# A change to a kernel

A Trainium2 kernel in Tile for eight cores. Each change is traced through the code before it is run; then its result is given, and at the end why.

## The inputs

From the reference program:

~~~python
D_MODEL = 1024
BATCH = 1
SEQ = 2048
DEPTH = 1
HEAD_DIM = 64
D_MIX = D_MODEL
D_RWKV = D_MIX // 2
D_FOX = D_MIX - D_RWKV
H_RWKV = D_RWKV // HEAD_DIM
H_FOX = D_FOX // HEAD_DIM
DECAY_LORA = 64
AAA_LORA = 64
Q_BLOCK = 128
NORM_EPS = 1e-6
GN_EPS = 64e-5
RW_COLS = 3 * D_RWKV + DECAY_LORA + AAA_LORA
FOX_COLS = 3 * D_FOX + H_FOX
GATE_COLS = D_MIX
D_IN_PROJ = RW_COLS + FOX_COLS + GATE_COLS
kernel_name = "hymba_rwkv7_fox_hybrid"
_first_inputs = setup_float32
_narrow_inputs = setup_float32
~~~

The reference program's inputs, by name, type and shape, before any split over the cores:

~~~text
x: bfloat16 [1, 2048, 1024]
norm_g: bfloat16 [1, 1024]
w_in: bfloat16 [1, 1024, 4232]
rw_mu: bfloat16 [1, 1664]
rw_w_up: bfloat16 [1, 64, 512]
rw_w0: bfloat16 [1, 512]
rw_a_up: bfloat16 [1, 64, 512]
rw_a0: bfloat16 [1, 512]
rw_k_k: bfloat16 [1, 512]
rw_k_a: bfloat16 [1, 512]
rw_r_k: bfloat16 [1, 8, 64]
rw_gn_g: bfloat16 [1, 512]
rw_gn_b: bfloat16 [1, 512]
fox_q_g: bfloat16 [1, 64]
fox_k_g: bfloat16 [1, 64]
fox_b_f: bfloat16 [1, 8]
w_out: bfloat16 [1, 1024, 1024]
final_g: bfloat16 [1024]
~~~

## The kernel

This version passes the check below. Parts that the changes do not touch are left out, as marked.

~~~python
import math
from itertools import zip_longest
import numpy as np
import ml_dtypes
import concourse.bass as bass
import concourse.tile as tile
from concourse import mybir
F32 = mybir.dt.float32
BF = mybir.dt.bfloat16
ACT = mybir.ActivationFunctionType
ALU = mybir.AluOpType
AX = mybir.AxisListType
GROUPS = [list(range(8))]
NEG = -1.0e30
def input_shard_spec():
    every = ("core_a", "core_b", "hbm")
    spec = {nm: (None, every) for nm in ("rw_w0", "rw_a0", "rw_k_k", "rw_k_a", "rw_gn_g", "rw_gn_b")}
    spec["rw_r_k"] = (None, every, None)
    spec["rw_w_up"] = (None, None, every)
    spec["rw_a_up"] = (None, None, every)
    return spec
def _constants():
    i = np.arange(128)
    eye = np.eye(128)
    same = (i[:, None] // 64) == (i[None, :] // 64)
    s = (i % 64)[:, None]
    t = np.arange(64)[None, :]
    cols = {}
    cols["ident"] = eye
    cols["mq"] = np.where(i[None, :] > i[:, None], NEG, 0.0)
    cols["mk"] = np.where(i[None, :] < i[:, None], NEG, 0.0)
    cols["ones"] = same * 1.0
    cols["swap"] = np.roll(eye, 64, axis=1)
# ... lines 34 to 38 left out
    def level(row, col, l):
        return ((row >> (l + 1)) == (col >> (l + 1))) & (((row >> l) & 1) == 1) & (((col >> l) & 1) == 0)
# ... lines 41 to 49 left out
def kernel(tc, ins, outs):
    nc = tc.nc
    out = outs[0]
    x = ins["x"]
    w_in = ins["w_in"]
    const_np, where = _constants()
    ncol = const_np.shape[1]
    ctab = nc.inline_tensor(const_np.astype(ml_dtypes.bfloat16), name="ctab")
    ftab_np = np.zeros((128, 144), np.float32)
    ftab_np[0:8, 0:8] = np.triu(np.ones((8, 8)), 1)
    ftab_np[0:8, 8:16] = 1.0
    i128 = np.arange(128)
    ftab_np[:, 16:144] = (i128[:, None] % 64) == (i128[None, :] % 64)
    ftab = nc.inline_tensor(ftab_np, name="ftab")
    WARM = 12
    mtab_np = np.ones((8, 4), np.float32)
    mtab_np[0, 0] = 0.0
    mtab = nc.inline_tensor(mtab_np, name="mtab")
    from contextlib import ExitStack
    with ExitStack() as es:
        cp = es.enter_context(tc.sbuf_pool(name="cp", bufs=1))
# ... lines 71 to 75 left out
        mid = tc.sbuf_pool(name="mid", bufs=1)
        mp_ = mid.__enter__()
        def T2(name):
            return mp_.tile([128, 1024], BF, name=name)
        early = tc.sbuf_pool(name="early", bufs=1)
        ep_ = early.__enter__()
        def PA(shape=(128, 512), dt=F32):
            return pa.tile(list(shape), dt, name="pa_t", tag="pa")
        def SC(shape=(128, 512), dt=F32):
            return psc.tile(list(shape), dt, name="ps_t", tag="ps")
        pid = nc.partition_id()
        idn = cp.tile([128, 128], BF, name="idn")
        consts = cp.tile([128, ncol - 128], BF, name="consts")
        def C(k):
            a, n = where[k]
            return idn[:] if k == "ident" else consts[:, a - 128:a - 128 + n]
        xa = ep_.tile([128, 2, 1024], BF, name="xa")
        xe = ep_.tile([4, 1024], BF, name="xe")
        def load_x(eng, j, q):
            eng.dma_start(out=xa[q * 64:q * 64 + 64, j, :], in_=x[0, bass.ds(pid * 64 + (j * 2 + q) * 512, 64), :])
        def load_xe(eng, b):
            eng.dma_start(out=xe[b:b + 1, :], in_=x[0, bass.ds(pid * 64 + (b * 512 - 1) if b else (pid * 64 + 511) & 511, 1), :])
        ngr = cp.tile([8, 128], BF, name="ngr")
        rows = cp.tile([12, 64], BF, name="rows")
        wl = ep_.tile([128, 8, 136], BF, name="wl")
        wv = w_in[0].rearrange("(k p) c -> p k c", p=128)
        wt = cp.tile([128, 8, 512], BF, name="wt")
        xm = cp.tile([4, 1], F32, name="xm")
        bfv = cp.tile([8, 1], BF, name="bfv")
        nc.scalar.preload_act_table_set("exp_and_others")
        nc.scalar.dma_start(out=idn[:], in_=ctab[:, 0:128])
        nc.sync.dma_start(out=ngr[:], in_=ins["norm_g"][0, :].rearrange("(k p) -> k p", p=128))
        load_x(nc.sync, 0, 0)
        load_x(nc.scalar, 0, 1)
        nc.sync.dma_start(out=wl[:, :, 0:128], in_=wv[:, :, 1536:1664])
        load_x(nc.scalar, 1, 0)
        load_x(nc.sync, 1, 1)
        nc.scalar.dma_start(out=wl[:, :, 128:136], in_=wv[:, :, 3200:3208])
        load_xe(nc.gpsimd, 0)
        load_xe(nc.gpsimd, 1)
        load_xe(nc.gpsimd, 2)
        load_xe(nc.gpsimd, 3)
        nc.sync.dma_start(out=xm[:], in_=mtab[bass.ds(pid, 1), :].rearrange("o (p c) -> (o p) c", c=1))
        nc.sync.dma_start(out=rows[3:5, :], in_=ins["rw_mu"][0, 1536:1664].rearrange("(i c) -> i c", i=2))
        nc.sync.dma_start(out=rows[0:3, :], in_=ins["rw_mu"][0, 0:1536].rearrange("(i c) -> i c", i=3)[:, bass.ds(pid * 64, 64)])
        for n, nm in enumerate(("rw_k_k", "rw_k_a", "rw_r_k", "rw_w0", "rw_a0", "fox_q_g", "fox_k_g")):
            src = ins[nm][0, :, :] if nm == "rw_r_k" else ins[nm][0:1, :]
            (nc.sync if n % 2 else nc.gpsimd).dma_start(out=rows[5 + n:6 + n, :], in_=src)
        nc.sync.dma_start(out=bfv[:], in_=ins["fox_b_f"][0, :].rearrange("(p o) -> p o", o=1))
        offs = [0, 512, 1024, 2688, 3208, 3720, 1664, 2176]
        def load_w(eng, s):
            eng.dma_start(out=wt[:, :, s * 64:s * 64 + 64], in_=wv[:, :, bass.ds(pid * 64 + offs[s], 64)])
        wup = cp.tile([128, 64], BF, name="wup")
        load_w(nc.sync, 1)
        nc.sync.dma_start(out=wup[0:64, :], in_=ins["rw_w_up"][0])
        nc.sync.dma_start(out=wup[64:128, :], in_=ins["rw_a_up"][0])
        load_w(nc.sync, 0)
        load_w(nc.sync, 2)
        nc.sync.dma_start(out=consts[:], in_=ctab[:, 128:])
        ft = cp.tile([128, 144], F32, name="ft")
        gnr = cp.tile([128, 2, 64], BF, name="gnr")
        eps6 = cp.tile([128, 5], F32, name="eps6")
        for i, v in enumerate((1e-6, 64e-5, -0.5, 10.0 * math.log(2.0), 1e-30)):
            nc.vector.memset(eps6[:, i:i + 1], v)
        qa = cp.tile([128, 2048], BF, name="qa")
        ka = cp.tile([128, 2048], BF, name="ka")
        pv = PA((128, 8), BF)
        nc.tensor.transpose(pv[:], ngr[:], C("ident")[0:8, 0:8])
        ng = cp.tile([128, 8], F32, name="ng")
        nc.vector.tensor_copy(ng[:], pv[:])
        ss = cp.tile([128, 3], F32, name="ss")
        rs = cp.tile([128, 3], F32, name="rs")
        rt = cp.tile([128, 3], F32, name="rt")
        own = [ep_.tile([128, 8, 128], BF, name="own%d" % b) for b in range(2)]
        own_l = ep_.tile([128, 2, 2, 64], BF, name="own_l")
        f_own = ep_.tile([8, 2, 2, 64], F32, name="f_own")
        hp = [hpb.tile([128, 8, 8, 128], BF, name="hp%d" % b, tag="hp%d" % b) for b in range(2)]
        hl = hpb.tile([128, 8, 2, 2, 64], BF, name="hl", tag="hl")
        f_all = cp.tile([8, 256], F32, name="f_all")
        bf32 = cp.tile([8, 1], F32, name="bf32")
        vec = cp.tile([128, 9], F32, name="vec")
        omu = cp.tile([128, 4], F32, name="omu")
        V = lambda i: vec[:, i:i + 1]
        he = ep_.tile([128, 8, 4], BF, name="he")
        pes = ep_.tile([128, 4], F32, name="pes")
        def norm_rows(n, src, i):
            sq = wk.tile([128, 1024], BF, name="sq", tag="sq", bufs=1)
            nc.scalar.activation(sq[0:n], src, ACT.Square, accum_out=ss[0:n, i:i + 1])
            nc.vector.tensor_scalar(rt[0:n, i:i + 1], ss[0:n, i:i + 1], 1.0 / 1024, 1e-6, ALU.mult, ALU.add)
            nc.gpsimd.tensor_tensor(rs[0:n, i:i + 1], rt[0:n, i:i + 1], eps6[0:n, 2:3], ALU.pow)
        def own_piece(j):
            norm_rows(128, xa[:, j, :], j)
            nc.vector.tensor_scalar_mul(xa[:, j, :], xa[:, j, :], rs[:, j:j + 1])
            for k0 in (0, 4):
                pt = PA((128, 4, 128), BF)
                for k in range(4):
                    nc.tensor.transpose(pt[:, k, :], xa[:, j, (k0 + k) * 128:(k0 + k + 1) * 128], C("ident"))
                nc.vector.tensor_tensor(own[j][:, k0:k0 + 4, :], pt[:], ng[:, k0:k0 + 4].unsqueeze(2).to_broadcast([128, 4, 128]), ALU.mult)
        low_done = []
        def own_low(j):
            pl = PA((128, 2, 64))
            for k in range(8):
                nc.tensor.matmul(pl[:], wl[:, k, 0:128], own[j][:, k, :], start=(k == 0), stop=(k == 7))
            lm = wk.tile([128, 2, 64], F32, name="lm", tag="lm", bufs=1)
            nc.scalar.activation(lm[:], pl[:], ACT.Copy, scale=omu[:, 3:4])
            nc.vector.scalar_tensor_tensor(lm[:, :, 1:64], pl[:, :, 0:63], V(3), lm[:, :, 1:64], ALU.mult, ALU.add)
            nc.vector.scalar_tensor_tensor(lm[:, :, 0], pes[:, 2 * j:2 * j + 2], V(3), lm[:, :, 0], ALU.mult, ALU.add)
            nc.scalar.activation(own_l[0:64, j], lm[0:64], ACT.Tanh)
            low_done.append(nc.vector.tensor_copy(own_l[64:128, j], lm[64:128]))
        def own_f(j):
            pf = PA((8, 128))
            for k in range(8):
                nc.tensor.matmul(pf[:], wl[:, k, 128:136], own[j][:, k, :], start=(k == 0), stop=(k == 7))
            nc.vector.tensor_scalar_add(f_own[:, j], pf[:].rearrange("p (q t) -> p q t", q=2), bf32[:])
        own_piece(0)
        norm_rows(4, xe[:], 2)
        nc.vector.tensor_mul(rs[0:4, 2:3], rs[0:4, 2:3], xm[:])
        nc.vector.tensor_scalar_mul(xe[:], xe[:], rs[0:4, 2:3])
        own_piece(1)
        pt = PA((128, 8, 4), BF)
        for k in range(8):
            nc.tensor.transpose(pt[:, k, :], xe[:, k * 128:(k + 1) * 128], C("ident")[0:4, 0:4])
        nc.vector.tensor_tensor(he[:], pt[:], ng[:].unsqueeze(2).to_broadcast([128, 8, 4]), ALU.mult)
        pv = PA((128, 12))
        for h in range(2):
            nc.tensor.matmul(pv[h * 64:h * 64 + 64, :], rows[0:12, :], C("ident")[0:12, 0:12], start=True, stop=True)
        nc.vector.tensor_copy(vec[0:64, 3:4], pv[0:64, 3:4])
        nc.vector.tensor_copy(vec[64:128, 3:4], pv[64:128, 4:5])
# ... lines 204 to 207 left out
        for k in range(8):
            nc.tensor.matmul(ple[:], wl[:, k, 0:128], he[:, k, :], start=(k == 0), stop=(k == 7))
        nc.vector.tensor_copy(pes[:], ple[:])
        own_low(0)
        own_low(1)
        nc.vector.tensor_copy(bf32[:], bfv[:])
        own_f(0)
        own_f(1)
        with tc.collective(replica_groups=GROUPS, shared_outs=[h[:] for h in hp] + [hl[:], f_all[:]], sems=4) as cc:
            def send(b):
                return cc.remote_dma_broadcast_einops(
                    hp[b][:].rearrange("p r k t -> p r (k t)"), own[b][:].rearrange("p k t -> p (k t)"),
                    remote_sem=cc.sems[b], repeat="R p c -> S p R c")
            trig = send(0)
            cc.remote_dma_broadcast_einops(
                hl[:].rearrange("p r j q t -> p r (j q t)"), own_l[:].rearrange("p j q t -> p (j q t)"),
                remote_sem=cc.sems[2], repeat="R p c -> S p R c")
            inc = cc.remote_dma_broadcast_einops(f_all[:], f_own[:].rearrange("p j q t -> p (j q t)"), remote_sem=cc.sems[3], rearrange="R S c -> S R c")
            send(1)
            cc.wait_inc(cc.sems[0], 16, acquire=[hp[0][:]])
            cc.wait_inc(cc.sems[2], 16, acquire=[hl[:]])
            cc.wait_inc(cc.sems[3], inc, acquire=[f_all[:]])
            cc.wait_inc(cc.sems[1], 16, acquire=[hp[1][:]])
        with tc.issue_after(low_done[-1].ins):
            load_w(nc.sync, 6)
            load_w(nc.scalar, 7)
            nc.sync.dma_start(out=ft[:], in_=ftab[:])
            load_w(nc.sync, 3)
            load_w(nc.scalar, 4)
            load_w(nc.sync, 5)
            nc.sync.dma_start(out=gnr[:, 0, :], in_=ins["rw_gn_g"][0, :].partition_broadcast(128))
            nc.sync.dma_start(out=gnr[:, 1, :], in_=ins["rw_gn_b"][0, :].partition_broadcast(128))
        hv = cp.tile([128, 9], F32, name="hv")
        nc.vector.tensor_scalar_mul(hv[:], vec[:], 0.5)
        oka = cp.tile([128, 1], F32, name="oka")
        nc.vector.tensor_scalar(oka[:], V(5), -0.5, 1.0, ALU.mult, ALU.add)
        gq = cp.tile([128, 1], F32, name="gq")
        nc.vector.tensor_copy(gq[64:128], pv[64:128, 11:12])
        nc.vector.tensor_scalar_mul(gq[0:64], pv[0:64, 10:11], 0.125)
        nc.vector.memset(qa[64:128, :], 0.0)
        nc.vector.memset(qa[64:67, :], 1.0)
        nc.vector.memset(ka[64:128, :], 0.0)
        nc.vector.memset(ka[64:70, :], 1.0)
        raw, mix = {}, {}
        for nm in ("r", "k", "v"):
            raw[nm] = mp_.tile([128, 2, 514], BF, name="raw_" + nm)
            nc.vector.memset(raw[nm][0:64, 0, 1:2], 0.0)
            mix[nm] = cp.tile([128, 1024], BF, name="mix_" + nm)
        vfs = cp.tile([128, 1024], BF, name="vfs")
        thw = mp_.tile([128, 16, 66], F32, name="thw")
        nc.vector.memset(thw[:, :, 0:2], 0.0)
        rst = mp_.tile([128, 8, 66], BF, name="rst")
# ... lines 260 to 262 left out
        cs = mp_.tile([128, 16, 66], F32, name="cs")
        ep = mp_.tile([128, 16, 66], BF, name="ep")
        em = mp_.tile([128, 16, 64], BF, name="em")
        ar = cp.tile([128, 2, 16, 64], BF, name="ar")
        nb = cp.tile([128, 16, 64], BF, name="nb")
        kt = cp.tile([128, 16, 64], BF, name="kt")
        rp = cp.tile([128, 16, 64], BF, name="rp")
        ect = cp.tile([128, 16], F32, name="ect")
        kp = cp.tile([128, 1024], BF, name="kp")
        rh = cp.tile([128, 16, 2, 64], BF, name="rh")
        nbt = cp.tile([128, 16, 64], BF, name="nbt")
        ktt = cp.tile([128, 16, 64], BF, name="ktt")
        vt = cp.tile([128, 16, 64], BF, name="vt")
        va = cp.tile([128, 16, 65], BF, name="va")
        nc.vector.memset(va[:, :, 64:65], 2.0)
        am = cp.tile([128, 16, 4, 64], BF, name="am")
        wu = cp.tile([128, 16, 2, 64], BF, name="wu")
        rpr = cp.tile([128, 16, 64], BF, name="rpr")
        pt_ = cp.tile([128, 16, 2, 64], BF, name="pt_")
        qq = cp.tile([128, 16, 64], BF, name="qq")
        H = cp.tile([128, 32, 64], BF, name="H")
        one8 = mp_.tile([8, 4, 64], F32, name="one8")
        nc.vector.memset(one8[:], 1.0)
        nc.vector.memset(one8[:, :, 0:1], 0.0)
        cex = cp.tile([8, 8], F32, name="cex")
        nc.vector.memset(cex[:], 0.0)
        with tc.issue_after(low_done[-1].ins):
            nc.gpsimd.memset(pt_[:], 0.0)
            nc.gpsimd.memset(H[:], 0.0)
        zt = cp.tile([128, 128], BF, name="zt")
        nc.vector.memset(zt[:], 0.0)
        lam = 0.5 * math.exp(-0.5)
        def proj2(s, j):
            p = PA()
            for k in range(8):
                for h in range(2):
                    nc.tensor.matmul(p[h * 64:h * 64 + 64, :], wt[:, k, s * 64:s * 64 + 64], hp[j][:, :, k, h * 64:h * 64 + 64], start=(k == 0), stop=(k == 7))
            return p
        qk = {}
        def projqk(b):
            p = SC()
            q = b % 2
            for k in range(8):
                nc.tensor.matmul(p[:], wt[:, k, 384:512], hp[b // 2][:, :, k, q * 64:q * 64 + 64], start=(k == 0), stop=(k == 7))
            s2 = wk.tile([128, 512], BF, name="s2", tag="b2")
            nc.scalar.activation(s2[:], p[:], ACT.Square)
            qk[b] = p, s2
        def qknorm(b):
            p, s2 = qk[b]
            pn = PA()
            nc.tensor.matmul(pn[:], C("ones"), s2[:], start=True, stop=True)
            ms = wk.tile([128, 512], F32, name="ms", tag="f4", bufs=4)
            nc.scalar.activation(ms[:], pn[:], ACT.Ln, scale=1.0 / 64, bias=eps6[:, 0:1])
            rn = wk.tile([128, 512], F32, name="rn", tag="f4", bufs=4)
            nc.scalar.activation(rn[:], ms[:], ACT.Exp, scale=-0.5)
            bs = slice(b * 512, (b + 1) * 512)
            nc.vector.scalar_tensor_tensor(qa[0:64, bs], p[0:64, :], gq[0:64], rn[0:64, :], ALU.mult, ALU.mult)
            nc.vector.scalar_tensor_tensor(ka[0:64, bs], p[64:128, :], gq[64:128], rn[64:128, :], ALU.mult, ALU.mult)
        def projraw(nm, s, j):
            p = proj2(s, j)
            rw_ = raw[nm]
            nc.scalar.copy(rw_[:, j, 2:514], p[:])
            ms_ = mix[nm][:, j * 512:(j + 1) * 512]
            nc.vector.tensor_scalar_mul(ms_, rw_[:, j, 2:514], omu[:, s:s + 1])
            nc.vector.tensor_copy(rw_[64:128, j, 1:2], rw_[0:64, j, 513:514])
            if j:
                nc.vector.tensor_copy(rw_[0:64, 1, 1:2], rw_[64:128, 0, 513:514])
            nc.vector.scalar_tensor_tensor(ms_, rw_[:, j, 1:513], V(s), ms_, ALU.mult, ALU.add)
        def projv(j):
            p = proj2(3, j)
            nc.scalar.copy(vfs[:, j * 512:(j + 1) * 512], p[:])
        def wa(b):
# ... lines 335 to 337 left out
            thb = wk.tile([128, 512], F32, name="thb", tag="f4", bufs=4)
# ... lines 339 to 347 left out
        def decays(j):
            js = slice(j * 8, j * 8 + 8)
            nc.scalar.activation(ep[:, js], cs[:, js], ACT.Exp, scale=-lam)
            nc.scalar.activation(em[:, js], cs[:, js, 2:66], ACT.Exp, scale=lam)
        HT = lambda name: wk.tile([128, 512], BF, name=name, tag=name, bufs=1)
        half_ = {}
        c3 = lambda a: a.rearrange("p (c t) -> p c t", t=64)
        def kkprep(j):
            kkr = HT("kkr")
            k2 = HT("k2")
            nc.vector.tensor_scalar_mul(kkr[:], mix["k"][:, j * 512:(j + 1) * 512], V(4))
            nc.vector.tensor_mul(k2[:], kkr[:], kkr[:])
            half_[j] = kkr, k2
            kf = HT("kf")
            nc.vector.tensor_scalar(kf[:], tha[:, j * 512:(j + 1) * 512], hv[:, 5:6], oka[:], ALU.mult, ALU.add)
            nc.gpsimd.tensor_mul(kp[:, j * 512:(j + 1) * 512], mix["k"][:, j * 512:(j + 1) * 512], kf[:])
        def kknorm(j):
            kkr, k2 = half_[j]
            pn = PA()
            nc.tensor.matmul(pn[:], C("ones"), k2[:], start=True, stop=True)
            km = wk.tile([128, 512], F32, name="km", tag="f4", bufs=4)
            nc.scalar.activation(km[:], pn[:], ACT.Ln, scale=float(2 ** 20), bias=eps6[:, 4:5])
            kn = wk.tile([128, 512], F32, name="kn", tag="f4", bufs=4)
            nc.scalar.activation(kn[:], km[:], ACT.Exp, scale=-0.5, bias=eps6[:, 3:4])
            na = HT("na")
            nc.vector.tensor_scalar(na[:], tha[:, j * 512:(j + 1) * 512], -0.5, -0.5, ALU.mult, ALU.add)
            kk = HT("kk")
            nc.vector.scalar_tensor_tensor(kk[:], kn[:], 1e12, kkr[:], ALU.min, ALU.mult)
            js = slice(j * 8, j * 8 + 8)
            bs = slice(j * 512, (j + 1) * 512)
            nc.vector.tensor_mul(ar[:, 0, js], c3(kk[:]), ep[:, js, 1:65])
            nb0 = HT("nb0")
            nc.vector.tensor_mul(nb0[:], kk[:], na[:])
            nc.vector.tensor_mul(nb[:, js], c3(nb0[:]), em[:, js])
            nc.vector.tensor_mul(ar[:, 1, js], c3(mix["r"][:, bs]), ep[:, js, 2:66])
            nc.vector.tensor_mul(kt[:, js], c3(kp[:, bs]), em[:, js])
            for h in range(2):
                T0 = j * 8 + h * 4
                for par in range(2):
                    nc.gpsimd.tensor_copy(rp[par * 64:par * 64 + 64, T0:T0 + 4, :], ar[h * 64:h * 64 + 64, 1, j * 8 + par:j * 8 + 8:2, :])
                    q = 1 - par
                    nc.gpsimd.tensor_copy(ect[q * 64:q * 64 + 64, T0:T0 + 4], ep[h * 64:h * 64 + 64, j * 8 + par:j * 8 + 8:2, 65])
        half = lambda d: d.rearrange("p (h m) c -> p m h c", h=2)
        def tok(j, src, dst, eng):
            p = PA((128, 4, 128), BF)
            for m in range(4):
                nc.tensor.transpose(p[:, m, :], src(j * 4 + m), C("ident"))
            eng(half(dst[:, j * 8:j * 8 + 8]), p[:].rearrange("p m (h c) -> p m h c", h=2))
        flat = lambda a: (lambda m: a[:, 2 * m:2 * m + 2, :].rearrange("p c t -> p (c t)"))
        plain = lambda a: (lambda m: a[:, m * 128:(m + 1) * 128])
        def tok_vt(j):
            p = PA((128, 4, 128))
            for m in range(4):
                nc.tensor.matmul(p[:, m, :], plain(mix["v"])(j * 4 + m), C("center"), start=True, stop=True)
            nc.scalar.copy(half(vt[:, j * 8:j * 8 + 8]), p[:].rearrange("p m (h c) -> p m h c", h=2))
        def tok_va(j):
            tok(j, plain(vfs), va[:, :, 0:64], nc.scalar.copy)
        def tok_rh(j):
            tok(j, flat(ar[:, 0]), rh[:, :, 0, :], nc.scalar.copy)
        def tok_nb(j):
            tok(j, flat(nb), nbt[:], nc.scalar.copy)
        def tok_kt(j):
            tok(j, flat(kt), ktt[:], nc.scalar.copy)
        fa = mp_.tile([8, 256], F32, name="fa")
        dd = fa[:].rearrange("p (b t) -> p b t", b=4)
        fb = mp_.tile([8, 256], F32, name="fb")
        fc = mp_.tile([8, 4, 64], F32, name="fc")
        dp = mp_.tile([8, 3, 256], BF, name="dp")
        off = cp.tile([8, 4], F32, name="off")
        lastdma = []
        def fgate_a():
            nc.scalar.activation(fa[:], f_all[:], ACT.Abs)
            nc.scalar.activation(fa[:], fa[:], ACT.Exp, scale=-1.0)
            nc.scalar.activation(fa[:], fa[:], ACT.Ln, bias=1.0)
            nc.gpsimd.tensor_scalar_min(fb[:], f_all[:], 0.0)
            nc.gpsimd.tensor_sub(fb[:], fa[:], fb[:])
            nc.vector.tensor_tensor_scan(fc[:].rearrange("p b t -> p (b t)"), one8[:].rearrange("p b t -> p (b t)"), fb[:], 0.0, ALU.mult, ALU.add)
            nc.vector.tensor_copy(cex[:, 4:8], fc[:, :, 63])
            for b in range(3):
                nc.vector.tensor_add(cex[:, b + 1:b + 2], cex[:, b:b + 1], cex[:, 4 + b:5 + b])
        def fgate_b():
            pc = PA((8, 4))
            nc.tensor.matmul(pc[:], ft[0:8, 0:8], cex[:, 4:8], start=True, stop=False)
            nc.tensor.matmul(pc[:], ft[0:8, 8:16], cex[:, 0:4], start=False, stop=True)
            nc.vector.tensor_copy(off[:], pc[:])
            nc.gpsimd.tensor_add(dd, fc[:], off[:].unsqueeze(2).to_broadcast([8, 4, 64]))
            ddf = fa[:]
            for i in range(3):
                nc.gpsimd.tensor_copy(dp[:, i, :], ddf)
                if i < 2:
                    nc.gpsimd.tensor_sub(ddf, ddf, dp[:, i, :])
            for i in range(3):
                for b in range(4):
                    lastdma.append(nc.sync.dma_start(
                        out=ka[64 + i:65 + i, b * 512:(b + 1) * 512].rearrange("o (r t) -> o r t", t=64),
                        in_=dp[:, i, b * 64:(b + 1) * 64]))
        def chunks(T):
            j, h, m = T // 8, (T % 8) // 4, T % 4
            for par in range(2):
                yield par, j * 8 + 2 * m + par, slice(h * 64, h * 64 + 64), slice(par * 64, par * 64 + 64)
        m4 = C("m4").rearrange("p (g t) -> p g t", t=64)
        b8 = lambda k: C(k).unsqueeze(1).to_broadcast([128, 8, 64])
        def group(g):
            gs = slice(g * 8, g * 8 + 8)
            for n, T0 in enumerate(range(g * 8, g * 8 + 8, 2)):
# ... lines 453 to 458 left out
                if n % 2:
                    at = wk.tile([128, 2, 4, 64], BF, name="at", tag="at", bufs=1)
# ... lines 461 to 465 left out
            A = wk.tile([128, 8, 64], BF, name="A", tag="tm")
# ... lines 467 to 472 left out
            X = wk.tile([128, 8, 64], BF, name="X", tag="X", bufs=4)
            XT = wk.tile([128, 8, 64], BF, name="XT", tag="XT", bufs=4)
            nc.vector.tensor_tensor(X[:], A[:], b8("eye2"), ALU.add)
            cts = {}
            for l in range(1, 6):
                ct = wk.tile([128, 8, 64], BF, name="ct%d" % l, tag="ct%d" % l, bufs=2)
                eng = nc.vector if l < 3 else nc.gpsimd
                eng.tensor_tensor(ct[:], am[:, gs, 0, :], b8("lt%d" % l), ALU.mult)
                cts[l] = ct
                if l == 1:
                    tm = wk.tile([128, 8, 64], BF, name="tm", tag="tm")
# ... lines 484 to 487 left out
            for i in range(8):
                T = g * 8 + i
# ... lines 490 to 492 left out
            for l in range(1, 6):
# ... lines 494 to 499 left out
                Z = wk.tile([128, 8, 64], BF, name="Z", tag="Z")
# ... lines 501 to 506 left out
                if l < 5:
# ... lines 508 to 513 left out
                    Xn = wk.tile([128, 8, 64], BF, name="Xn", tag="X", bufs=4)
                    nc.scalar.copy(Xn[:], p1[:])
                    X = Xn
                XTn = wk.tile([128, 8, 64], BF, name="XTn", tag="XT", bufs=4)
                nc.vector.tensor_tensor(XTn[:], p2[:], XT[:], ALU.add)
                XT = XTn
            yield
            for i0 in range(0, 8, 4):
                p = PA((128, 4, 2, 64))
                for i in range(4):
                    T = g * 8 + i0 + i
# ... lines 525 to 529 left out
            for i in range(8):
                T = g * 8 + i
                for par, c, hsl, psl in chunks(T):
                    nc.tensor.matmul(p[psl, i, :], wu[psl, T, 0, :], nbt[psl, T, :], start=True, stop=True)
            for par in range(2):
                psl = slice(par * 64, par * 64 + 64)
                nc.vector.tensor_tensor(pt_[psl, gs, 1 - par, :], p[psl], C("eye2")[psl].unsqueeze(1).to_broadcast([64, 8, 64]), ALU.add)
            p = PA((128, 8, 64))
            for i in range(8):
                T = g * 8 + i
                for par, c, hsl, psl in chunks(T):
                    nc.tensor.matmul(p[psl, i, :], nbt[psl, T, :], wu[psl, T, 1, :], start=True, stop=False)
                    nc.tensor.matmul(p[psl, i, :], ktt[psl, T, :], vt[psl, T, :], start=False, stop=True)
            nc.scalar.copy(qq[:, gs], p[:])
            p = PA((128, 8, 64))
            for i in range(8):
                T = g * 8 + i
                for par, c, hsl, psl in chunks(T):
                    nc.tensor.matmul(p[psl, i, :], wu[psl, T, 0, :], am[psl, T, 1, :], start=True, stop=True)
            nc.vector.tensor_tensor(rpr[:, gs], p[:], rp[:, gs], ALU.add)
        E_ = mybir.EngineType
        man = tc.manual_schedule(engines={E_.PE, E_.Activation, E_.DVE})
        man.__enter__()
        warm = PA()
        for i in range(WARM):
            nc.tensor.matmul(warm[:], C("ident"), own[1][:, 0:4, :], start=True, stop=True)
        G0, G1_ = group(0), group(1)
        projraw("k", 1, 0)
        wa(0)
# ... lines 559 to 579 left out
        next(G1_)
        tok_rh(0)
        next(G0)
        next(G1_)
# ... lines 584 to 589 left out
        next(G1_)
        tok_nb(0)
        next(G0)
        next(G1_)
        tok_kt(0)
        next(G0)
        tok_vt(1)
# ... lines 597 to 611 left out
        projqk(3)
        next(G0, None)
        next(G1_)
        qknorm(3)
        next(G0, None)
        next(G1_)
        nc.scalar.preload_act_table_set("exp_and_others")
        man.__exit__(None, None, None)
        early.__exit__(None, None, None)
        mid.__exit__(None, None, None)
        lp = es.enter_context(tc.sbuf_pool(name="late", bufs=1, reuse_waits="tile"))
        yt = lp.tile([128, 16, 128], BF, name="yt")
        sgt = lp.tile([128, 16, 128], BF, name="sgt")
        G1 = lp.tile([128, 16, 64], BF, name="G1")
        B1 = lp.tile([128, 16, 64], BF, name="B1")
        bon = lp.tile([128, 16], F32, name="bon")
        rkp = lp.tile([128, 1024], BF, name="rkp")
        vb = lp.tile([128, 16, 64], BF, name="vb")
        gp = [lp.tile([128, 4, 128], BF, name="gp%d" % i) for i in range(2)]
        for g_ in gp:
            nc.gpsimd.memset(g_[:], 0.0)
            nc.gpsimd.memset(g_[:, :, 0:3], 1.0)
        man = tc.manual_schedule(engines={mybir.EngineType.PE})
        man.__enter__()
        def chain():
            for cg in range(31):
                T, par = cg // 2, cg % 2
                q = 1 - par
                qsl = slice(q * 64, q * 64 + 64)
                p = PA((128, 64))
                nc.tensor.matmul(p[:], C("swap"), qq[:, T, :], start=True, stop=(cg == 0))
                if cg:
                    nc.tensor.matmul(p[:], pt_[:, T, :, :], H[:, cg, :], start=False, stop=True)
                nc.scalar.activation(H[qsl, cg + 1, :], p[qsl, :], ACT.Copy, scale=ect[qsl, T:T + 1])
                yield
        def bonus():
            nc.gpsimd.tensor_mul(rkp[:], mix["r"][:], kp[:])
            nc.gpsimd.tensor_scalar(rkp[:], rkp[:], V(6), None, ALU.mult)
            p = SC((128, 8, 128), BF)
            for m in range(8):
                nc.tensor.transpose(p[:, m, :], mix["v"][:, m * 128:(m + 1) * 128], C("ident"))
            for j in range(2):
                nc.scalar.copy(half(vb[:, j * 8:j * 8 + 8]), p[:, j * 4:j * 4 + 4].rearrange("p m (h c) -> p m h c", h=2))
            pb = SC((128, 8, 2))
            for m in range(8):
                nc.tensor.matmul(pb[:, m, :], rkp[:, m * 128:(m + 1) * 128], C("ones")[:, 0:128:64], start=True, stop=True)
            nc.vector.tensor_scalar_mul(
                bon[:].rearrange("p (j h m) -> p j m h", j=2, h=2), pb[:].rearrange("p (j m) h -> p j m h", j=2), 0.5)
        nc.vector.tensor_scalar_mul(gnr[:], gnr[:], 0.5)
        def gates(b):
            p = PA((128, 4, 128))
            q, j = b % 2, b // 2
            for i in range(4):
                if i:
                    yield
                for k in range(8):
                    for e in range(2):
                        nc.tensor.matmul(p[e * 64:e * 64 + 64, i, :], hp[j][:, 2 * i + e, k, q * 64:q * 64 + 64], wt[:, k, 256:384], start=(k == 0), stop=(k == 7))
            th = wk.tile([128, 4, 128], F32, name="th", tag="f4", bufs=4)
            nc.scalar.activation(th[:], p[:], ACT.Tanh, scale=0.5)
            bs = slice(b * 4, b * 4 + 4)
            nc.vector.scalar_tensor_tensor(sgt[:, bs, :], th[:], 1.0, p[:], ALU.add, ALU.mult)
            nc.gpsimd.tensor_tensor(G1[:, bs], sgt[:, bs, 0:64], gnr[:, 0, :].unsqueeze(1).to_broadcast([128, 4, 64]), ALU.mult)
            t1 = wk.tile([128, 4, 64], F32, name="tb", tag="tb", bufs=1)
            nc.gpsimd.tensor_tensor(t1[:], vb[:, bs], bon[:, bs].unsqueeze(2).to_broadcast([128, 4, 64]), ALU.mult)
            nc.gpsimd.tensor_tensor(t1[:], t1[:], gnr[:, 1, :].unsqueeze(1).to_broadcast([128, 4, 64]), ALU.add)
            nc.gpsimd.tensor_tensor(B1[:, bs], t1[:], sgt[:, bs, 0:64], ALU.mult)
        def fox_max(G):
            mp = wk.tile([128, 4, 4], F32, name="mp", tag="mp")
            if G < 3:
                nc.vector.memset(mp[:], NEG)
            for i4 in range(4):
                i = G * 4 + i4
                for kb in range(G + 1):
                    n = 512 if kb < G else (i4 + 1) * 128
                    p = psc.tile([128, 512], F32, name="ps_t", tag="ps")
                    nc.tensor.matmul(p[:, :n], qa[:, i * 128:(i + 1) * 128], ka[:, kb * 512:kb * 512 + n], start=True, stop=(kb < G))
                    if kb == G:
                        nc.tensor.matmul(p[:, n - 128:n], C("ident"), C("mq"), start=False, stop=True)
                    nc.vector.reduce_max(mp[:, i4, kb:kb + 1], p[:, :n], AX.X)
                    yield
            gm = wk.tile([128, 4], F32, name="gm", tag="gm")
            nc.vector.tensor_reduce(gm[:], mp[:], AX.X, ALU.max, negate=True)
            g_ = gp[G % 2]
            for i in range(3):
                nc.vector.tensor_copy(g_[:, :, 3 + i], gm[:])
                if i < 2:
                    nc.vector.tensor_sub(gm[:], gm[:], g_[:, :, 3 + i])
            yield
            p = psc.tile([128, 512], F32, name="pg_t", tag="ps")
            for i4 in range(4):
                nc.tensor.matmul(p[:, i4 * 128:(i4 + 1) * 128], g_[:, i4, :], C("ident"), start=True, stop=True)
            nc.vector.tensor_copy(qa[64:70, G * 512:(G + 1) * 512], p[0:6, :])
        def fox_out(G):
            acc = po.tile([128, 4, 65], F32, name="po_t", tag="po")
            nj = 4 * G + 4
            nc.tensor.matmul(acc[:], zt[:], va[:, 0:4, :], start=True, stop=False)
            es_ = {}
            LAG = 2
            for j in range(nj + LAG):
                if j < nj:
                    q0 = max(0, j - 4 * G) * 128
                    p = PA() if G else SC()
                    diag = j >= 4 * G
                    nc.tensor.matmul(p[:, q0:512], ka[:, j * 128:(j + 1) * 128], qa[:, G * 512 + q0:(G + 1) * 512], start=True, stop=not diag)
                    if diag:
                        nc.tensor.matmul(p[:, q0:q0 + 128], C("ident"), C("mk"), start=False, stop=True)
                    e = wk.tile([128, 512], BF, name="e", tag="e", bufs=4)
                    nc.scalar.activation(e[:, q0:512], p[:, q0:512], ACT.Exp)
                    es_[j] = e
                jj = j - LAG
                if jj >= 0:
                    e = es_.pop(jj)
                    for i4 in range(max(0, jj - 4 * G), 4):
                        nc.tensor.matmul(acc[:, i4, :], e[:, i4 * 128:(i4 + 1) * 128], va[:, jj, :], start=False, stop=(jj == nj - 1 and i4 == 3))
                if j < nj + LAG - 1:
                    yield
            rl = wk.tile([128, 4, 1], F32, name="rl", tag="rl")
            nc.vector.reciprocal(rl[:], acc[:, :, 64:65])
            gs = slice(G * 4, G * 4 + 4)
            ob = lp.tile([128, 4, 64], BF, name="ob%d" % G)
            obs[G] = ob
            nc.vector.tensor_tensor(ob[:], acc[:, :, 0:64], rl[:].to_broadcast([128, 4, 64]), ALU.mult)
        obs = {}
        def fox_gate(G):
            gs = slice(G * 4, G * 4 + 4)
            nc.vector.tensor_tensor(yt[:, gs, 64:128], obs[G][:], sgt[:, gs, 64:128], ALU.mult)
        def rw_out(b):
            bs = slice(b * 4, b * 4 + 4)
            p = PA((128, 4, 64))
            for i in range(4):
                T = b * 4 + i
                for par in range(2):
                    psl = slice(par * 64, par * 64 + 64)
                    o = p[psl, i, :]
                    nc.tensor.matmul(o, am[psl, T, 3, :], vt[psl, T, :], start=True, stop=False)
                    nc.tensor.matmul(o, am[psl, T, 1, :], wu[psl, T, 1, :], start=False, stop=False)
                    nc.tensor.matmul(o, rpr[psl, T, :], H[psl, 2 * T + par, :], start=False, stop=True)
            y2 = wk.tile([128, 4, 64], F32, name="y2", tag="y2")
            nc.scalar.activation(y2[:], p[:], ACT.Square)
            vr = wk.tile([128, 4, 1], F32, name="vr", tag="vr")
            nc.vector.tensor_reduce(vr[:, :, 0], y2[:], AX.X, ALU.add)
            nc.vector.tensor_scalar(vr[:], vr[:], 1.0 / 64, 64e-5, ALU.mult, ALU.add)
            nc.gpsimd.tensor_tensor(vr[:], vr[:], eps6[:, 2:3].unsqueeze(1).to_broadcast([128, 4, 1]), ALU.pow)
            yn = wk.tile([128, 4, 64], BF, name="yn", tag="yn")
            nc.vector.tensor_tensor(yn[:], p[:], vr[:].to_broadcast([128, 4, 64]), ALU.mult)
            nc.vector.tensor_tensor(yn[:], yn[:], G1[:, bs], ALU.mult)
            nc.vector.tensor_tensor(yt[:, bs, 0:64], yn[:], B1[:, bs], ALU.add)
        wo = lp.tile([128, 8, 1024], BF, name="wo")
        xr = lp.tile([128, 4, 512], BF, name="xr")
        fg = lp.tile([128, 512], BF, name="fg")
        with tc.issue_after(lastdma[-1].ins):
            nc.sync.dma_start(out=wo[0:64], in_=ins["w_out"][0, 0:512, :].rearrange("(r p) d -> p r d", p=64))
            nc.sync.dma_start(out=wo[64:128], in_=ins["w_out"][0, 512:1024, :].rearrange("(r p) d -> p r d", p=64))
            for d in range(2):
                ds = slice(d * 64, d * 64 + 64)
                nc.sync.dma_start(out=xr[ds], in_=x[0].rearrange("(b n) c -> n b c", b=4)[bass.ds(pid * 64, 64), :, d * 512:(d + 1) * 512])
                nc.sync.dma_start(out=fg[ds, :], in_=ins["final_g"][d * 512:(d + 1) * 512].partition_broadcast(64))
        og = {}
        ya_all = hpb.tile([128, 4, 8, 64], BF, name="ya_all", tag="hl")
        yas = [ya_all[:, b] for b in range(4)]
        tcc = []
        def tailA(b):
            p = PA((128, 4, 128), BF)
            for i in range(4):
                nc.tensor.transpose(p[:, i, :], yt[:, b * 4 + i, :], C("ident"))
            yo = wk.tile([128, 8, 64], BF, name="yo", tag="yo")
            nc.vector.tensor_copy(yo[:].rearrange("p s t -> p (s t)"), p[:].rearrange("p i t -> p (i t)"))
            cc = tcc[0]
            inc = cc.remote_dma_broadcast_einops(yas[b], yo[:], remote_sem=cc.sems[b], rearrange="R p S t -> S p R t")
            cc.wait_inc(cc.sems[b], inc, acquire=[yas[b]])
        def tailB(b):
            ya = yas[b]
            p = PA()
            for r in range(8):
                for d in range(2):
                    nc.tensor.matmul(p[d * 64:d * 64 + 64, :], ya[:, r, :], wo[:, r, d * 512:(d + 1) * 512], start=(r == 0), stop=(r == 7))
            res = wk.tile([128, 512], F32, name="res", tag="f4", bufs=4)
            nc.vector.tensor_tensor(res[:], p[:], xr[:, b, :], ALU.add)
            sq = wk.tile([128, 1024], BF, name="sq", tag="sq", bufs=1)
            fs = wk.tile([128, 1], F32, name="fs", tag="fs")
            nc.scalar.activation(sq[:, 0:512], res[:], ACT.Square, accum_out=fs[:])
            tst[b] = (res, fs)
        tst = {}
        def tailC(b):
            res, fs = tst[b]
            pf = PA((128, 1))
            nc.tensor.matmul(pf[:], ft[:, 16:144], fs[:], start=True, stop=True)
            fr = wk.tile([128, 1], F32, name="fr", tag="fr")
            nc.vector.tensor_scalar(fr[:], pf[:], 1.0 / 1024, 1e-6, ALU.mult, ALU.add)
            nc.gpsimd.tensor_tensor(fr[:], fr[:], eps6[:, 2:3], ALU.pow)
            oo = wk.tile([128, 512], BF, name="oo", tag="b2")
            nc.vector.scalar_tensor_tensor(oo[:], res[:], fr[:], fg[:], ALU.mult, ALU.mult)
            o = og[b]
            cc = tcc[0]
            inc = cc.remote_dma_broadcast_einops(o, oo[:], remote_sem=cc.sems[4 + b], repeat="R p c -> S p R c")
            cc.wait_inc(cc.sems[4 + b], inc, acquire=[o])
            for d in range(2):
                (nc.sync if d else nc.scalar).dma_start(
                    out=out[0, b * 512:(b + 1) * 512, d * 512:(d + 1) * 512].rearrange("(r t) c -> t r c", r=8), in_=o[d * 64:d * 64 + 64])
        def open_tail():
            for h in range(2):
                t = hpb.tile([128, 8, 8, 128], BF, name="og%d" % h, tag="hp%d" % h)
                v = t[:].rearrange("p r k t -> p (r k t)")
                for e in range(2):
                    og[2 * h + e] = v[:, e * 4096:(e + 1) * 4096].rearrange("p (r c) -> p r c", r=8)
            cm = tc.collective(replica_groups=GROUPS, shared_outs=[ya_all[:]] + [og[b] for b in range(4)], sems=8)
            tcc.append(es.enter_context(cm))
        def run(gen):
            for _ in gen:
                pass
        def steps(gen, n):
            for _ in range(n):
                next(gen, None)
        ch, m0, o0, m1, m2, o1 = chain(), fox_max(0), fox_out(0), fox_max(1), fox_max(2), fox_out(1)
        gt = [gates(b) for b in range(4)]
        units = [lambda: tok_rh(1), lambda: projv(0), lambda: bonus(), lambda: run(gt[0]), lambda: tok_nb(1), lambda: run(gt[1]), lambda: tok_kt(1),
                 lambda: steps(m0, 2), lambda: projv(1), lambda: steps(m0, 2), lambda: tok_va(0), lambda: run(m0), lambda: tok_va(1),
                 lambda: run(gt[2]), lambda: steps(o0, 3), lambda: run(o0), lambda: run(gt[3])]
        for n, u in enumerate(units):
            if n % 2 == 0 or n > 9:
                next(G1_, None)
            steps(ch, 1)
            u()
        run(G1_)
        for i in range(4):
            steps(ch, 1)
            steps(m1, 2)
        steps(ch, 1)
        steps(m2, 1)
        run(m1)
        for i in range(13):
            steps(ch, 1)
            steps(m2, 1)
            if i >= 2:
                steps(o1, 1)
        run(ch)
        run(m2)
        run(o1)
        m3, o2 = fox_max(3), fox_out(2)
        steps(m3, 2)
        rw_out(0)
        steps(m3, 1)
        rw_out(1)
        steps(m3, 2)
        fox_gate(0)
        fox_gate(1)
        steps(m3, 1)
        open_tail()
        steps(o2, 2)
        steps(m3, 2)
        tailA(0)
        tailA(1)
        for i in range(8):
            steps(m3, 1)
            steps(o2, 1)
        steps(m3, 1)
        tailB(0)
        steps(o2, 2)
        run(m3)
        tailB(1)
        steps(o2, 1)
        tailC(0)
        rw_out(2)
        run(o2)
        fox_gate(2)
        rw_out(3)
        tailC(1)
        o3 = fox_out(3)
        steps(o3, 2)
        tailA(2)
        steps(o3, 9)
        tailB(2)
        steps(o3, 3)
        tailC(2)
        run(o3)
        fox_gate(3)
        tailA(3)
        tailB(3)
        tailC(3)
        man.__exit__(None, None, None)
~~~

## The check

Each version is built for the chip and then run in the instruction-level simulator with its race detector on. The run must end, and the outputs must be finite and agree with the reference within bounds. A version can fail by a data race, a semaphore race, a deadlock, NaN or inf, wrong values, a read of memory that it has not written, or a refusal by the build. The simulator fills memory that was never written with NaN and refuses most reads of bytes that still belong to an earlier tile. Tile gives a tile its slot at its first write; tiles of one tag take their slots in the order in which the code first writes them, while other ready work may be reordered; a deadlock over slots is found when the kernel is built.

## Change 1, to the kernel above

~~~diff
--- before.py
+++ after.py
@@ -84,6 +84,9 @@
         def SC(shape=(128, 512), dt=F32):
             return psc.tile(list(shape), dt, name="ps_t", tag="ps")
         pid = nc.partition_id()
+        E_ = mybir.EngineType
+        man0 = tc.manual_schedule(engines={E_.PE, E_.Activation, E_.DVE, E_.Pool, E_.SP})
+        man0.__enter__()
         idn = cp.tile([128, 128], BF, name="idn")
         consts = cp.tile([128, ncol - 128], BF, name="consts")
         def C(k):
@@ -115,23 +118,22 @@
         load_xe(nc.gpsimd, 1)
         load_xe(nc.gpsimd, 2)
         load_xe(nc.gpsimd, 3)
-        nc.sync.dma_start(out=xm[:], in_=mtab[bass.ds(pid, 1), :].rearrange("o (p c) -> (o p) c", c=1))
         nc.sync.dma_start(out=rows[3:5, :], in_=ins["rw_mu"][0, 1536:1664].rearrange("(i c) -> i c", i=2))
         nc.sync.dma_start(out=rows[0:3, :], in_=ins["rw_mu"][0, 0:1536].rearrange("(i c) -> i c", i=3)[:, bass.ds(pid * 64, 64)])
+        nc.sync.dma_start(out=xm[:], in_=mtab[bass.ds(pid, 1), :].rearrange("o (p c) -> (o p) c", c=1))
         for n, nm in enumerate(("rw_k_k", "rw_k_a", "rw_r_k", "rw_w0", "rw_a0", "fox_q_g", "fox_k_g")):
             src = ins[nm][0, :, :] if nm == "rw_r_k" else ins[nm][0:1, :]
             (nc.sync if n % 2 else nc.gpsimd).dma_start(out=rows[5 + n:6 + n, :], in_=src)
-        nc.sync.dma_start(out=bfv[:], in_=ins["fox_b_f"][0, :].rearrange("(p o) -> p o", o=1))
         offs = [0, 512, 1024, 2688, 3208, 3720, 1664, 2176]
         def load_w(eng, s):
             eng.dma_start(out=wt[:, :, s * 64:s * 64 + 64], in_=wv[:, :, bass.ds(pid * 64 + offs[s], 64)])
         wup = cp.tile([128, 64], BF, name="wup")
         load_w(nc.sync, 1)
+        load_w(nc.sync, 0)
+        load_w(nc.sync, 2)
         nc.sync.dma_start(out=wup[0:64, :], in_=ins["rw_w_up"][0])
         nc.sync.dma_start(out=wup[64:128, :], in_=ins["rw_a_up"][0])
-        load_w(nc.sync, 0)
-        load_w(nc.sync, 2)
-        nc.sync.dma_start(out=consts[:], in_=ctab[:, 128:])
+        nc.sync.dma_start(out=bfv[:], in_=ins["fox_b_f"][0, :].rearrange("(p o) -> p o", o=1))
         ft = cp.tile([128, 144], F32, name="ft")
         gnr = cp.tile([128, 2, 64], BF, name="gnr")
         eps6 = cp.tile([128, 5], F32, name="eps6")
@@ -139,6 +141,9 @@
             nc.vector.memset(eps6[:, i:i + 1], v)
         qa = cp.tile([128, 2048], BF, name="qa")
         ka = cp.tile([128, 2048], BF, name="ka")
+        nc.vector.memset(qa[64:128, :], 0.0)
+        nc.vector.memset(ka[64:128, :], 0.0)
+        nc.vector.memset(qa[64:67, :], 1.0)
         pv = PA((128, 8), BF)
         nc.tensor.transpose(pv[:], ngr[:], C("ident")[0:8, 0:8])
         ng = cp.tile([128, 8], F32, name="ng")
@@ -164,7 +169,6 @@
             nc.vector.tensor_scalar(rt[0:n, i:i + 1], ss[0:n, i:i + 1], 1.0 / 1024, 1e-6, ALU.mult, ALU.add)
             nc.gpsimd.tensor_tensor(rs[0:n, i:i + 1], rt[0:n, i:i + 1], eps6[0:n, 2:3], ALU.pow)
         def own_piece(j):
-            norm_rows(128, xa[:, j, :], j)
             nc.vector.tensor_scalar_mul(xa[:, j, :], xa[:, j, :], rs[:, j:j + 1])
             for k0 in (0, 4):
                 pt = PA((128, 4, 128), BF)
@@ -187,11 +191,14 @@
             for k in range(8):
                 nc.tensor.matmul(pf[:], wl[:, k, 128:136], own[j][:, k, :], start=(k == 0), stop=(k == 7))
             nc.vector.tensor_scalar_add(f_own[:, j], pf[:].rearrange("p (q t) -> p q t", q=2), bf32[:])
+        norm_rows(128, xa[:, 0, :], 0)
         own_piece(0)
         norm_rows(4, xe[:], 2)
+        norm_rows(128, xa[:, 1, :], 1)
         nc.vector.tensor_mul(rs[0:4, 2:3], rs[0:4, 2:3], xm[:])
         nc.vector.tensor_scalar_mul(xe[:], xe[:], rs[0:4, 2:3])
         own_piece(1)
+        nc.scalar.dma_start(out=consts[:], in_=ctab[:, 128:])
         pt = PA((128, 8, 4), BF)
         for k in range(8):
             nc.tensor.transpose(pt[:, k, :], xe[:, k * 128:(k + 1) * 128], C("ident")[0:4, 0:4])
@@ -213,12 +220,24 @@
         nc.vector.tensor_copy(bf32[:], bfv[:])
         own_f(0)
         own_f(1)
+        load_w(nc.scalar, 6)
+        load_w(nc.scalar, 7)
+        load_w(nc.scalar, 3)
+        load_w(nc.scalar, 4)
+        load_w(nc.scalar, 5)
+        nc.scalar.dma_start(out=ft[:], in_=ftab[:])
+        nc.scalar.dma_start(out=gnr[:, 0, :], in_=ins["rw_gn_g"][0, :].partition_broadcast(128))
+        nc.scalar.dma_start(out=gnr[:, 1, :], in_=ins["rw_gn_b"][0, :].partition_broadcast(128))
+        pt_ = cp.tile([128, 16, 2, 64], BF, name="pt_")
+        H = cp.tile([128, 32, 64], BF, name="H")
         with tc.collective(replica_groups=GROUPS, shared_outs=[h[:] for h in hp] + [hl[:], f_all[:]], sems=4) as cc:
             def send(b):
                 return cc.remote_dma_broadcast_einops(
                     hp[b][:].rearrange("p r k t -> p r (k t)"), own[b][:].rearrange("p k t -> p (k t)"),
                     remote_sem=cc.sems[b], repeat="R p c -> S p R c")
-            trig = send(0)
+            send(0)
+            nc.gpsimd.memset(pt_[:], 0.0)
+            nc.gpsimd.memset(H[:], 0.0)
             cc.remote_dma_broadcast_einops(
                 hl[:].rearrange("p r j q t -> p r (j q t)"), own_l[:].rearrange("p j q t -> p (j q t)"),
                 remote_sem=cc.sems[2], repeat="R p c -> S p R c")
@@ -228,15 +247,6 @@
             cc.wait_inc(cc.sems[2], 16, acquire=[hl[:]])
             cc.wait_inc(cc.sems[3], inc, acquire=[f_all[:]])
             cc.wait_inc(cc.sems[1], 16, acquire=[hp[1][:]])
-        with tc.issue_after(low_done[-1].ins):
-            load_w(nc.sync, 6)
-            load_w(nc.scalar, 7)
-            nc.sync.dma_start(out=ft[:], in_=ftab[:])
-            load_w(nc.sync, 3)
-            load_w(nc.scalar, 4)
-            load_w(nc.sync, 5)
-            nc.sync.dma_start(out=gnr[:, 0, :], in_=ins["rw_gn_g"][0, :].partition_broadcast(128))
-            nc.sync.dma_start(out=gnr[:, 1, :], in_=ins["rw_gn_b"][0, :].partition_broadcast(128))
         hv = cp.tile([128, 9], F32, name="hv")
         nc.vector.tensor_scalar_mul(hv[:], vec[:], 0.5)
         oka = cp.tile([128, 1], F32, name="oka")
@@ -244,9 +254,6 @@
         gq = cp.tile([128, 1], F32, name="gq")
         nc.vector.tensor_copy(gq[64:128], pv[64:128, 11:12])
         nc.vector.tensor_scalar_mul(gq[0:64], pv[0:64, 10:11], 0.125)
-        nc.vector.memset(qa[64:128, :], 0.0)
-        nc.vector.memset(qa[64:67, :], 1.0)
-        nc.vector.memset(ka[64:128, :], 0.0)
         nc.vector.memset(ka[64:70, :], 1.0)
         raw, mix = {}, {}
         for nm in ("r", "k", "v"):
@@ -278,17 +285,12 @@
         am = cp.tile([128, 16, 4, 64], BF, name="am")
         wu = cp.tile([128, 16, 2, 64], BF, name="wu")
         rpr = cp.tile([128, 16, 64], BF, name="rpr")
-        pt_ = cp.tile([128, 16, 2, 64], BF, name="pt_")
         qq = cp.tile([128, 16, 64], BF, name="qq")
-        H = cp.tile([128, 32, 64], BF, name="H")
         one8 = mp_.tile([8, 4, 64], F32, name="one8")
         nc.vector.memset(one8[:], 1.0)
         nc.vector.memset(one8[:, :, 0:1], 0.0)
         cex = cp.tile([8, 8], F32, name="cex")
         nc.vector.memset(cex[:], 0.0)
-        with tc.issue_after(low_done[-1].ins):
-            nc.gpsimd.memset(pt_[:], 0.0)
-            nc.gpsimd.memset(H[:], 0.0)
         zt = cp.tile([128, 128], BF, name="zt")
         nc.vector.memset(zt[:], 0.0)
         lam = 0.5 * math.exp(-0.5)
@@ -360,7 +362,7 @@
             half_[j] = kkr, k2
             kf = HT("kf")
             nc.vector.tensor_scalar(kf[:], tha[:, j * 512:(j + 1) * 512], hv[:, 5:6], oka[:], ALU.mult, ALU.add)
-            nc.gpsimd.tensor_mul(kp[:, j * 512:(j + 1) * 512], mix["k"][:, j * 512:(j + 1) * 512], kf[:])
+            nc.vector.tensor_mul(kp[:, j * 512:(j + 1) * 512], mix["k"][:, j * 512:(j + 1) * 512], kf[:])
         def kknorm(j):
             kkr, k2 = half_[j]
             pn = PA()
@@ -547,7 +549,7 @@
                 for par, c, hsl, psl in chunks(T):
                     nc.tensor.matmul(p[psl, i, :], wu[psl, T, 0, :], am[psl, T, 1, :], start=True, stop=True)
             nc.vector.tensor_tensor(rpr[:, gs], p[:], rp[:, gs], ALU.add)
-        E_ = mybir.EngineType
+        man0.__exit__(None, None, None)
         man = tc.manual_schedule(engines={E_.PE, E_.Activation, E_.DVE})
         man.__enter__()
         warm = PA()
@@ -825,29 +827,33 @@
                 next(gen, None)
         ch, m0, o0, m1, m2, o1 = chain(), fox_max(0), fox_out(0), fox_max(1), fox_max(2), fox_out(1)
         gt = [gates(b) for b in range(4)]
-        units = [lambda: tok_rh(1), lambda: projv(0), lambda: bonus(), lambda: run(gt[0]), lambda: tok_nb(1), lambda: run(gt[1]), lambda: tok_kt(1),
-                 lambda: steps(m0, 2), lambda: projv(1), lambda: steps(m0, 2), lambda: tok_va(0), lambda: run(m0), lambda: tok_va(1),
-                 lambda: run(gt[2]), lambda: steps(o0, 3), lambda: run(o0), lambda: run(gt[3])]
+        units = [lambda: tok_rh(1), lambda: steps(m0, 2), lambda: projv(0), lambda: bonus(), lambda: steps(m0, 3), lambda: run(gt[0]), lambda: tok_nb(1), lambda: run(m0), lambda: tok_kt(1),
+                 lambda: run(gt[1]), lambda: tok_va(0), lambda: steps(m1, 2), lambda: steps(o0, 2), lambda: steps(m1, 2), lambda: steps(o0, 2), lambda: steps(m1, 2), lambda: run(o0),
+                 lambda: steps(m1, 2)]
         for n, u in enumerate(units):
             if n % 2 == 0 or n > 9:
                 next(G1_, None)
             steps(ch, 1)
             u()
         run(G1_)
-        for i in range(4):
-            steps(ch, 1)
-            steps(m1, 2)
+        steps(m1, 1)
         steps(ch, 1)
+        projv(1)
+        steps(ch, 1)
+        run(gt[2])
+        run(m1)
+        steps(ch, 1)
+        tok_va(1)
         steps(m2, 1)
-        run(m1)
-        for i in range(13):
+        for i in range(14):
             steps(ch, 1)
             steps(m2, 1)
             if i >= 2:
                 steps(o1, 1)
         run(ch)
+        run(o1)
+        run(gt[3])
         run(m2)
-        run(o1)
         m3, o2 = fox_max(3), fox_out(2)
         steps(m3, 2)
         rw_out(0)
@@ -856,20 +862,21 @@
         steps(m3, 2)
         fox_gate(0)
         fox_gate(1)
-        steps(m3, 1)
         open_tail()
+        for i in range(3):
+            steps(m3, 1)
+            steps(o2, 1)
+        tailA(0)
+        tailA(1)
+        for i in range(7):
+            steps(m3, 1)
+            steps(o2, 1)
+        steps(m3, 2)
+        tailB(0)
         steps(o2, 2)
         steps(m3, 2)
-        tailA(0)
-        tailA(1)
-        for i in range(8):
-            steps(m3, 1)
-            steps(o2, 1)
-        steps(m3, 1)
-        tailB(0)
-        steps(o2, 2)
+        tailB(1)
         run(m3)
-        tailB(1)
         steps(o2, 1)
         tailC(0)
         rw_out(2)
~~~

### Trace

1. Hunks in order.
 - `man0` opens over PE, Activation, DVE, Pool, SP.
 - SP loads reorder: `xm` after `rows`; `load_w` 0 and 2 before `wup`; `bfv` last; `consts` leaves.
 - Three `qa`/`ka` memsets move up, ahead of the `pv` transpose.
 - `norm_rows` leaves `own_piece`; the order is 0, `xe`, 1 (`sq`, `ss`, `rt`, `rs`).
 - `consts` loads on scalar after `own_piece(1)`.
 - Eight loads (`wt` slots 6, 7, 3, 4, 5, `ft`, `gnr`) move before the collective, all of them on scalar now; their `issue_after` goes.
 - `pt_` and `H` are made earlier; their Pool memsets sit inside the collective after `send(0)`.
 - `kp` multiply moves from Pool to DVE.
 - `man0` closes before `man` opens.
 - `units` becomes 18 entries; the m1/m2/o1 loops and the tail are rearranged (`pa`, `ps`, `po`, `hp0`, `hp1`, `hl`).

2. `man0`. Can fixed order on five engines close a cycle? Each queue follows the order of one sequential program, so an instruction waits only on earlier text, unless a slot is held by a tile whose last reader is later. That tile is `pv = PA((128, 12))`: its last readers are `nc.vector.tensor_copy(gq[64:128], pv[64:128, 11:12])` and the next line, after `own_f(1)`. DVE now reaches them only after the `own_f(1)` add. In between come `ple` (allocation in omitted lines), two `pl` and two `pf`. Each of those is read soon after its matmuls by ACT or DVE in text order. Slots come from a free pool, so `pv` costs one slot and the others recycle; two slots suffice. The `pa` buffer count is in omitted lines. A strict rotation over fewer than six slots would block; the free-pool rule makes that remote.

3. SP loads. First readers: `rows` by the `pv` matmul, `xm` by `tensor_mul(rs[0:4, 2:3], ...)`, `bfv` by `tensor_copy(bf32[:], bfv[:])`, `wup` later in `wa`. All loads still precede their readers in the text, so the generated waits cover them.

4. Memsets. `qa[64:128]=0`, then `qa[64:67]=1`; nothing else touches `qa` before. `ka[64:128]=0` is early, `ka[64:70]=1` stays later, and the `lastdma` copies into `ka[64:67]` come later still. The contents that the memsets leave are unchanged: `qa` rows 64-66 one and 67-127 zero; `ka` rows 64-69 one.

5. Norms. `own_piece(0)` reads `rs[:, 0:1]`, written by the call just above. `own_piece(1)` reads `rs[:, 1:2]`, written by `norm_rows(128, xa[:, 1, :], 1)`, which reads `xa[:, 1]` before its in-place scaling. `norm_rows(4, ...)` writes column 2 only, and the `xm` product follows it. `sq` has one slot and ACT alone writes it. DVE waits on Pool's `pow`, whose input `rt` DVE wrote earlier: no cycle.

6. `consts`. Does anything use it before the scalar load? Up to `own_piece(1)` only `C("ident")` appears, which returns `idn[:]`. The next printed uses are `C("ones")` and the masks, much later. The omitted lines 204-207 follow the load in the text. ACT issues the load after its third Square, and the tile has no earlier accessor to wait for.

7. Scalar loads. `wt`, `ft` and `gnr` are created above. Slots 6, 7, 3, 4, 5 cover columns 192-511, untouched by slots 0-2. Their first reads (`projqk`, `proj2(3, j)`, `gates`, `fgate_b`, `gnr` scaling) are later. The removed `issue_after` gave at most a NoSync edge, so no data wait disappears. `trig` has no printed reader.

8. Collective. Are Pool memsets legal inside it? The tail collective already encloses Pool work such as the `pow` in `tailC`. `pt_` and `H` are SBUF and local. On a core `send(0)` needs `own[0]`; then come the memsets, the `own_l` and `f_own` sends, `send(1)`, and only then the waits. Every core sends all four before it waits, so sems 0-3 are met whatever the skew. `hp`, `hl` and `f_all` are first tenants of their slots. Semaphore amounts (16, 16, `inc`, 16) are unchanged.
 `H` and `pt_` are zeroed before the ACT and DVE writes of the same tiles; Tile tracks that dependency by name.

9. `kp` on DVE: inputs `mix["k"]` and `kf` are SBUF tiles starting at partition 0, output SBUF bf16; legal. `kf` comes from the preceding DVE instruction, and Tile supplies that wait, which the Trainium skill's Vector engine page says the pipeline drain alone does not give.

10. Group 1 against `units`. `next(G1_)` runs at n = 0, 2, 4, 6, 8, then 10 to 17. `tok_nb(1)` moves from n=4 (after three nexts) to n=6 (after four); `tok_kt(1)` from n=6 (after four) to n=8 (after five). Does the last segment, which reads `nbt` and `ktt`, run at the fourth or fifth next? It comes after the last `yield` following five levels. The yields inside group are partly omitted. What is printed: `run(G1_)` still follows, and the rate doubles from n=10. That spacing makes sense only if the segment comes after n=9, later than both moves. `tok_rh(1)` stays at n=0. The exact count stays open, but a fault is unlikely.

11. Chain against group 1. Unit n issues cg=n. At n=16, cg=16 reads `qq[:, 8]` and `pt_[:, 8]` after 5+7=12 nexts; the earlier list had 12 at n=16 as well. At n=17, cg=17 has 13. After `run(G1_)` come cg=18, 19, 20, then 14 trips cover 21 to 30, with the extras absorbed by `next(gen, None)`. `rw_out` follows `run(ch)`.

12. Fox order. m0 has 5 yields: 2+3, then `run(m0)` at n=7 writes `qa[64:70, 0:512]`. `tok_va(0)` at n=10 follows `projv(0)` at n=2. o0 starts at n=12, needs `va[:, 0:4]`, and ends at n=16. m1 has 8+1 yields: four times 2, one more, and `run(m1)` writes `qa`. m2 first steps after that, so `mp` and `gm` never overlap between generators. o1 starts at i=2, after o0 freed `acc`, and needs `va[:, 0:8]`. Its 10 nexts fit i=2 to 11. m2 ends on its 14th next, at i=12. `run(gt[0])` at n=5 follows `bonus` at n=3, so `vb` and `bon` are written.

13. Tail. m3 needs 18 nexts: 2+1+2+3+7+2=17 before `tailB(0)`, 18 with the next pair. o2 takes 3+7+2+1=13, and `run(o2)` closes it before `fox_gate(2)`. o3 follows `run(m3)`. `tailA(0)` and `tailA(1)` follow `rw_out(0)`, `rw_out(1)` and both gates. `open_tail` reuses tags `hp0`, `hp1`, `hl`; the last `hp` reader is `run(gt[3])`, placed after `run(o1)` and thus before it. Each core's PE issues the `tailA` transposes before `tailB` waits for the peers.

14. Buffers in the tail: `res` tiles of b=0 and 1 live to `tailC(0)` and `tailC(1)`, two of four `f4` slots, with every `gates` tile done. `po` holds o2 until `run(o2)`, then o3. PSUM operands stay on DVE and ACT; no Pool instruction gains one.

15. Weighing: no certain fault stands. The riskiest new access is the read of `nbt` and `ktt` by group 1 after later transposes, closed by the position of its last segment after the final `yield` and the n>9 stepping; next is the long-held `pv` bank, closed by free-pool slots. The forecast is that the version will run through with unchanged values.

Verdict before the run: it passes the check (chance of passing: 79 in 100).

### Result

The version passed the check.

## Why change 1 passed

A near version read memory that it had not written, or went out of bounds:

~~~text
concourse.bass_interp.WorkerFailure: Worker process crashed during simulation: 1 (exit code 1), 2 (exit code 1), 3 (exit code 1), 4 (exit code 1), 5 (exit code 1), 6 (exit code 1), 7 (exit code 1), 8 (exit code 1)
Worker 1 raised RuntimeError: Attempt to read data for sbuf tensor vb_1523 (id: 166) accessed memory that's potentially conflicting with
- cs_367 (line 270, id: 59)
(The other workers' errors are in this exception's `raised`, and on stderr.)
~~~

From that version to this one:

~~~diff
--- before.py
+++ after.py
@@ -828,5 +828,5 @@
         ch, m0, o0, m1, m2, o1 = chain(), fox_max(0), fox_out(0), fox_max(1), fox_max(2), fox_out(1)
         gt = [gates(b) for b in range(4)]
-        units = [lambda: tok_rh(1), lambda: steps(m0, 2), lambda: projv(0), lambda: steps(m0, 3), lambda: run(gt[0]), lambda: tok_nb(1), lambda: run(m0), lambda: tok_kt(1),
+        units = [lambda: tok_rh(1), lambda: steps(m0, 2), lambda: projv(0), lambda: bonus(), lambda: steps(m0, 3), lambda: run(gt[0]), lambda: tok_nb(1), lambda: run(m0), lambda: tok_kt(1),
                  lambda: run(gt[1]), lambda: tok_va(0), lambda: steps(m1, 2), lambda: steps(o0, 2), lambda: steps(m1, 2), lambda: steps(o0, 2), lambda: steps(m1, 2), lambda: run(o0),
                  lambda: steps(m1, 2)]
@@ -846,7 +846,5 @@
         tok_va(1)
         steps(m2, 1)
-        steps(ch, 1)
-        bonus()
-        for i in range(13):
+        for i in range(14):
             steps(ch, 1)
             steps(m2, 1)
~~~

The place where the near version broke is the order of `bonus()` and `gates`. `gates(b)` reads `vb[:, bs]` and `bon[:, bs]` in its `t1` multiply, and only `bonus()` writes either tile. In the new `units`, `lambda: bonus()` stands at n=3, before `run(gt[0])` at n=5 and `run(gt[1])` at n=9. `run(gt[2])` and `run(gt[3])` come later still. So each read follows a write of the same tile in the text, and Tile adds the wait.

The near version had no `bonus()` in `units`. It called it after `tok_va(1)`, when gt[0], gt[1] and gt[2] had already been emitted. Tile cannot make a read wait for a write that the code emits later.

`vb` belongs to the `late` pool, entered after `mid` closed, and `cs` was a `mid` tile. The message names that pair: a read of `vb_1523` touched memory "potentially conflicting with" `cs_367`. That the blamed read is gt[0]'s is likely, since it comes first.

The rule comes from the check's text and the message: most reads of bytes that still belong to an earlier tile are refused, and this one was. The kernel before the change was protected in the same way, with `bonus()` at n=2 and `run(gt[0])` at n=3.

On a chip. No chip run of this version is shown, and a pass in the simulator leaves that open.

The trace in hindsight. The forecast was right. Step 12 decided it: "`run(gt[0])` at n=5 follows `bonus` at n=3, so `vb` and `bon` are written". The recount agrees. The 18 entries, the chain's cg=18 to 20 and 21 to 30, m2's end at i=12 and m3's 17 nexts also check.

No count is false. Step 8 is wrong in treating the `cc.wait_inc` calls as waits that each core reaches after its sends: such a call here only declares a count and holds no engine, and the wait falls on this core's later accesses of the buffers in `acquire=`. Its conclusion that the counts are met still stands. Step 15 ranked `nbt`/`ktt` and the `pv` bank as riskiest and left `vb` out.

Step 2 rested on an unprinted `pa` count and on assumed free-pool slots. Step 10 rested on omitted group lines and guessed from "That spacing makes sense". The pass settles that neither blocks this build nor gives a bad read in the simulator. It does not say how many slots or yields there are.

To carry over. When hand-ordered units of generators are reshuffled, check for each tile of a pool entered over a closed one that the unit which writes it is emitted before the first unit that reads it, since Tile cannot order a read behind a write emitted later.
